# A change to a kernel

A Trainium2 kernel in raw Bass. Each change is traced through the code before it is run; then its result is given, and at the end why.

## The inputs

From the reference program:

~~~python
D_MODEL = 1024
BATCH = 1
SEQ = 512
DEPTH = 1
PLE_DIM = 256
D_MIX = D_MODEL
CONV_CH = D_MIX // 2
CONV_GROUPS = 8
CONV_WIDTH = 31
ATTN_WIDTH = D_MIX - CONV_CH
HEAD_DIM = 64
N_HEADS = ATTN_WIDTH // HEAD_DIM
ROT_DIM = HEAD_DIM // 4
ROPE_THETA = 500000.0
MOBA_BLOCK = 256
MOBA_TOPK = 3
Q_CHUNK = 16
N_GROUPS = 4
EXPERTS_PER_GROUP = 8
N_EXPERTS = N_GROUPS * EXPERTS_PER_GROUP
TOPK_IN_GROUP = 2
D_EXPERT = D_MODEL // 4
IN_COLS = 2 * CONV_CH + 3 * ATTN_WIDTH
EPS = 1e-6
kernel_name = 'hymba_conformer_moba_hmoe_block'
_drawn_inputs = setup_inputs
def setup_inputs(seed: int = 0) -> dict:
    key = jax.random.key(seed)
    ks = jax.random.split(key, 24)
    f32 = jnp.float32
    nrm = lambda k, shape, s: jax.random.normal(k, shape, f32) * s
    L = DEPTH
    return {
        'x': nrm(ks[0], (BATCH, SEQ, D_MODEL), 1.0),
        'p': nrm(ks[1], (DEPTH, BATCH, SEQ, PLE_DIM), 1.0),
        'g_mix': 1.0 + nrm(ks[2], (L, D_MODEL), 0.02),
        'w_in': nrm(ks[3], (L, D_MODEL, IN_COLS), D_MODEL ** -0.5),
        'w_dw': nrm(ks[4], (L, CONV_WIDTH, CONV_CH), CONV_WIDTH ** -0.5),
        'b_dw': nrm(ks[5], (L, CONV_CH), 0.02),
        'conv_ln_g': 1.0 + nrm(ks[6], (L, CONV_CH), 0.02),
        'conv_ln_b': nrm(ks[7], (L, CONV_CH), 0.02),
        'beta_conv': 1.0 + nrm(ks[8], (L, CONV_CH), 0.02),
        'beta_attn': 1.0 + nrm(ks[9], (L, ATTN_WIDTH), 0.02),
        'w_out': nrm(ks[10], (L, D_MIX, D_MODEL), D_MIX ** -0.5),
        'g_ffn': 1.0 + nrm(ks[11], (L, D_MODEL), 0.02),
        'w_group': nrm(ks[12], (L, D_MODEL, N_GROUPS), D_MODEL ** -0.5),
        'b_group': nrm(ks[13], (L, N_GROUPS), 0.01),
        'w_erouter': nrm(ks[14], (L, N_GROUPS, D_MODEL, EXPERTS_PER_GROUP), D_MODEL ** -0.5),
        'b_erouter': nrm(ks[15], (L, N_GROUPS, EXPERTS_PER_GROUP), 0.01),
        'w_gate': nrm(ks[16], (L, N_EXPERTS, D_MODEL, D_EXPERT), D_MODEL ** -0.5),
        'w_up': nrm(ks[17], (L, N_EXPERTS, D_MODEL, D_EXPERT), D_MODEL ** -0.5),
        'w_down': nrm(ks[18], (L, N_EXPERTS, D_EXPERT, D_MODEL), D_EXPERT ** -0.5),
        'g_ple': 1.0 + nrm(ks[19], (L, D_MODEL), 0.02),
        'w_ple_gate': nrm(ks[20], (L, D_MODEL, D_MODEL), D_MODEL ** -0.5),
        'b_ple_gate': nrm(ks[21], (L, D_MODEL), 0.02),
        'w_ple_proj': nrm(ks[22], (L, PLE_DIM, D_MODEL), PLE_DIM ** -0.5),
        'g_final': 1.0 + nrm(ks[23], (D_MODEL,), 0.02),
    }
def setup_inputs(seed=0):
    import zlib
    import numpy as np
    out = dict(_drawn_inputs(seed))
    spreads = {}
    factors = {'conv_ln_g': 10.525,
     'conv_ln_b': 11.102,
     'beta_conv': 11.3,
     'beta_attn': 10.546,
     'b_group': 31.334,
     'b_erouter': 34.079,
     'g_ple': 64.0,
     'b_ple_gate': 64.0,
     'g_final': 8.495,
     'g_ffn': 4.983}
    for name, (base, spread) in spreads.items():
        noise = np.random.default_rng([zlib.crc32(name.encode()), seed]).standard_normal(out[name].shape)
        drawn = base * np.exp(spread * noise) if base else spread * noise
        out[name] = __import__('jax').numpy.asarray(drawn.astype(out[name].dtype))
    for name, factor in factors.items():
        out[name] = (out[name] * factor).astype(out[name].dtype)
    return out
~~~

## The kernel

This version passes the check below. Parts that the changes do not touch are left out, as marked.

~~~python
from contextlib import ExitStack
import concourse.bass as bass
import concourse.mybir as mybir
import numpy as np
F32 = mybir.dt.float32
F32R = mybir.dt.float32r
I32 = mybir.dt.int32
BF16 = mybir.dt.bfloat16
ALU = mybir.AluOpType
ACT = mybir.ActivationFunctionType
AX = mybir.AxisListType
P = 128
D = 1024
S = 512
TT = S // P
DK = D // P
CH = 512
CM = CH // P
NH = 8
DH = 64
TAPS = 31
GLU2, GLU3, TURN, EARLY = 20, 34, 57, 71
TAPS_BY = (78, 85, 92, 99) + tuple(range(100, 112))
EPS = 1e-6
NG, NE, EG = 4, 32, 8
NR = NG + NE
F = 256
FK = F // P
BIG, SMALL = 96, 32
PARTS = tuple((lo, lo + SMALL, lo // BIG) for lo in range(0, P, SMALL))
FIXED = 3
SLOTS = 3
STRAIGHT = NE // 2 - 2
DOWN_PARTS = (2, 2, 4)
PAIRS = NE // 2
SORTED = PAIRS - FIXED
MIDDLE = SORTED - 0.5
LARGE = 1.0e6
MOST = PAIRS + 18
HALVES = MOST // 2
LISTS = MOST + 2
STEPS = (S - SMALL + P - 1) // P
PD = 256
PK = PD // P
NOWHERE = 4 * S
ROOTS = 3 * TT + 2
LAST_RS = 2 * TT + 2
FAR = 3.0e38
ROT, THETA = 16, 500000.0
C_ID, C_UP, C_ROT, C_IOTA = 0, P, 2 * P, 3 * P
C_MASK = 4 * P
C_COS = C_MASK + S
C_SIN = C_COS + S
C_RANK = C_SIN + S
C_GRP = C_RANK + NE
C_TOK = C_GRP + NG
C_ROW = C_TOK + 2 * TT
C_THR = C_ROW + 2 * TT
C_TWO = C_THR + STEPS
C_KEY = C_TWO + HALVES - PAIRS // 2
C_FIX = C_KEY + NE
C_WANT = C_FIX + NE
C_COL = C_WANT + NE
C_NUM = C_COL + 2
C_END = C_NUM + 4 * TT
PM = TAPS + 4
Q_BETA = CM * PM
Q_MIX, Q_FFN, Q_PLE = Q_BETA + CM, Q_BETA + CM + DK, Q_BETA + CM + 2 * DK
Q_RB = Q_BETA + CM + 3 * DK
Q_END = Q_RB + 1
def constants():
# ... lines 72 to 89 left out
    c[:, C_TOK:C_TOK + 2 * TT] = NOWHERE - np.tile(tok, (1, 2))
# ... lines 91 to 102 left out
    c[:, C_NUM + 1:C_NUM + 4 * TT:2] = NOWHERE // P - 1 - np.tile(np.arange(TT), 2)[None, :]
    return c
class Banks:
    def __init__(self, full, free):
        self.full, self.free = full, free
        self.place, self.count = {}, [0] * len(full)
    def use(self, name, bank):
        self.count[bank] += 1
        self.place[name] = (bank, self.count[bank])
    def bank(self, name):
        return self.place[name][0]
    def wait_full(self, eng, name):
        b, n = self.place[name]
        eng.wait_ge(self.full[b], n)
    def wait_free(self, eng, name):
        b, n = self.place[name]
        if n > 1:
            eng.wait_ge(self.free[b], n - 1)
    def wait_emptied(self, eng, name):
        b, n = self.place[name]
        eng.wait_ge(self.free[b], n)
# ... lines 124 to 166 left out
def build(nc, x, w_in, w_out, w_r, w_gate, w_up, w_down, w_pg, w_pp, pT, b_pg, g_final, prm, cst, out):
    ctx = ExitStack()
    with ctx:
        def sb(name, shape, dt=F32):
            return ctx.enter_context(nc.sbuf_tensor(name, shape, dt))
        def over(name, start, lo, k, n):
            return nc.alloc_sbuf_tensor_at(name, [P, k, n], F32R, offset=start + 4 * lo)
        def sem(name):
            return ctx.enter_context(nc.semaphore(name))
        rows_d = nc.dram_tensor("rows_d", [S, D], F32).ap()
        x1_d = nc.dram_tensor("x1_d", [S, D], F32).ap()
        y_d = nc.dram_tensor("y_d", [2 * S, D], F32).ap()
        bias_d = nc.dram_tensor("bias_d", [NR, 1], F32).ap()
# ... lines 180 to 205 left out
        lg = sb("lg", [P, TT, NR])
        rt = sb("rt", [P, 8, TT, NE])
        hot = sb("hot", [P, 2, TT, NE])
        sm = sb("sm", [P, 8, TT])
# ... lines 210 to 226 left out
        ycur = sb("ycur", [P, 2], I32)
        def ar(lo, n):
            return arena[:, lo:lo + n]
        ident = c[:, C_ID:C_ID + P]
# ... lines 231 to 249 left out
        U = S + TAPS - 1
# ... lines 251 to 253 left out
        free = 5120
        cmp8 = rt[:, 1, 0, 0:2 * TT * STEPS].rearrange("p (j g) -> p j g", j=2 * TT)
        passhot = ar(free, 2 * TT * LISTS).rearrange("p (j g) -> p j g", j=2 * TT)
        numhot = ar(free + 2 * TT * LISTS, 4 * TT * LISTS).rearrange("p (j a g) -> p j a g", j=2 * TT, a=2)
# ... lines 258 to 264 left out
        flat = [wring[:, s].rearrange("p a n -> p (a n)") for s in range(2)]
        win = [flat[i // 3][:, (i % 3) * 4096:(i % 3 + 1) * 4096].rearrange("p (k n) -> p k n", k=DK)
               for i in (0, 1, 3, 0, 2)]
        woc = flat[1][:, 4096:8192].rearrange("p (m n) -> p m n", m=CM)
# ... lines 269 to 288 left out
        def raw_to(r):
            m = 2 * (r // 4) + r % 2
            return (qT if r % 4 < 2 else kT)[:, m, :]
        def slot_of(n):
            return n % SLOTS if n < STRAIGHT else (STRAIGHT % SLOTS, (STRAIGHT + 1) % SLOTS)[n % 2]
        def aside(n, a):
            return isinstance(n, int) and n == SLOTS and a == 0
        def up_aside():
            return xs[:].rearrange("p t n -> p (t n)").rearrange("p (w k n) -> p w k n", w=2, k=DK)
        def up_w(w, a):
            words = wring[:, w, a, 0:4096] if w < 2 else (mix[:, 0:4096], ar(10240, 4096))[a]
            return words.rearrange("p (w k n) -> p w k n", w=2, k=DK)
        def dn_w(w, a):
            words = wring[:, w, a, 4096:6144] if w < 2 else ar(8192, FK * D)
            return words.rearrange("p (k n) -> p k n", k=FK)
        def dn_cols(w, a, k, half):
            cols = slice(half * 512, (half + 1) * 512)
            if (w, a) != (2, 1):
                return dn_w(w, a)[:, k, cols]
            if (k, half) == (1, 1):
                return lnr[:, :]
            return c[:, C_MASK + k * D + half * 512:C_MASK + k * D + (half + 1) * 512]
        pb = [ctx.enter_context(nc.psum_tensor(f"bank{i}", [P, 512], F32)) for i in range(8)]
        banks = Banks([sem(f"bank_full{i}") for i in range(8)], [sem(f"bank_free{i}") for i in range(8)])
        plan_banks(banks)
        def bk(name):
            return pb[banks.bank(name)]
        def filled(ins, name):
            ins.then_inc(banks.full[banks.bank(name)], 1)
        def emptied(ins, name):
            ins.then_inc(banks.free[banks.bank(name)], 1)
        x_loaded = [sem(f"x_loaded{t}") for t in range(TT)]
        x_again = sem("x_again")
        hT_hi_ready = sem("hT_hi_ready")
        win_hi_ready = [sem(f"win_hi_ready{i}") for i in range(5)]
        win_lo_ready = [sem(f"win_lo_ready{i}") for i in range(5)]
        win_loaded = [sem(f"win_loaded{i}") for i in range(5)]
        woc_loaded, woa_loaded = sem("woc_loaded"), sem("woa_loaded")
        ident_loaded = sem("ident_loaded")
        const_loaded = sem("const_loaded")
        wr_loaded = sem("wr_loaded")
        eps_set = sem("eps_set")
        prm_loaded = sem("prm_loaded")
        ple_loaded = sem("ple_loaded")
        x1_stored, x1_loaded = sem("x1_stored"), sem("x1_loaded")
        aside_loaded = sem("aside_loaded")
        pg_loaded = [sem(f"pg_loaded{h}") for h in range(2)]
        bias_loaded = sem("bias_loaded")
        last_loaded = sem("last_loaded")
        pads_set = sem("pads_set")
        root_ready = sem("root_ready")
        xn_ready = sem("xn_ready")
        tap_done = sem("tap_done")
        rows_taken = [sem(f"rows_taken{g}") for g in range(2)]
        turned = sem("turned")
        rows_back = [sem(f"rows_back{g}") for g in range(2)]
        sq_added = sem("sq_added")
        csq_added = sem("csq_added")
        wr_scaled = sem("wr_scaled")
# ... lines 348 to 406 left out
        out_stored = sem("out_stored")
        def wait(eng, s, v):
            if not isinstance(v, int) or v > 0:
                eng.wait_ge(s, v)
        def number(eng, ap, least, most):
            return eng.value_load(ap, min_val=least, max_val=most)
        def all_passes(eng, one):
            for s in range(2):
                one(s, s, 0)
            eng.wait_ge(plan_ready, 1)
            half = number(eng, halves[0:1, 0:1], PAIRS // 2, HALVES)
            with eng.Fori(1, half) as i:
                for s in range(2):
                    one(2 * i + s, s, i)
            return half
        block = ctx.enter_context(nc.Block())
        @block.sync
        def _(sp):
            for t in range(TT):
                sp.dma_start(xs[:, t, :], x[t * P:(t + 1) * P, :]).then_inc(x_loaded[t], 16)
            w_in_k = w_in.rearrange("(p k) n -> p k n", k=DK)
            for i in (0, 1, 2, 4):
                sp.dma_start(win[i], w_in_k[:, :, i * 512:(i + 1) * 512]).then_inc(win_loaded[i], 16)
            sp.dma_start(c[:, P:C_MASK], cst[:, P:C_MASK]).then_inc(const_loaded, 16)
            sp.dma_start(c[:, C_MASK:C_END], cst[:, C_MASK:C_END]).then_inc(const_loaded, 16)
            sp.dma_start(wr[:], w_r.rearrange("(p k) n -> p k n", k=DK)).then_inc(wr_loaded, 16)
            banks.wait_full(sp, ("val", CM - 1))
            sp.dma_start(win[3], w_in_k[:, :, 3 * 512:4 * 512]).then_inc(win_loaded[3], 16)
            def take_rows(g):
                if g == 0:
                    banks.wait_emptied(sp, ("val", CM - 1))
                for j in range(4):
                    banks.wait_emptied(sp, ("raw", 4 * g + j))
                    for hh in range(2):
                        sp.dma_start(rows16[g][32 * j + ROT * hh:32 * j + ROT * (hh + 1), :],
                                     raw_to(4 * g + j)[hh * DH:hh * DH + ROT, :]).then_inc(rows_taken[g], 16)
            def put_rows(g):
                sp.wait_ge(turned, 2 * g + 2)
                for j in range(4):
                    for hh in range(2):
                        sp.dma_start(raw_to(4 * g + j)[hh * DH:hh * DH + ROT, :],
                                     rows16[g][32 * j + ROT * hh:32 * j + ROT * (hh + 1), :]).then_inc(rows_back[g], 16)
            take_rows(0)
            put_rows(0)
            sp.wait_ge(prm_loaded, 16)
            sp.dma_start(bias_d, pr[0:NR, Q_RB:Q_RB + 1]).then_inc(rbias_stored, 16)
            banks.wait_full(sp, ("v", TT - 1))
            sp.dma_start(woc, w_out[0:CH, :].rearrange("(m p) n -> p m n", p=P)).then_inc(woc_loaded, 16)
# ... lines 455 to 460 left out
            def expert(g, a):
                if isinstance(g, int) and g < FIXED:
                    return 2 * g + a
                return number(sp, order[0:1, bass.ds(g, 1), a], 0, NE - 1)
            def load_up(w, n, a):
                for i, src in enumerate((w_gate, w_up)):
                    sp.dma_start(up_w(w, a)[:, i],
                                 src[bass.ds(expert(n, a), 1)].rearrange("e (p k) n -> p (e k) n", k=DK)
                                 ).then_inc(up_loaded[w], 16)
            def load_down(w, n, a):
                src = w_down[bass.ds(expert(n, a), 1)].rearrange("e (p k) n -> p (e k) n", k=FK)
                if (w, a) != (2, 1):
                    sp.dma_start(dn_w(w, a), src).then_inc(dn_loaded[w], 16)
                    return
                sp.dma_start(c[:, C_MASK:C_MASK + D], src[:, 0, :]).then_inc(dn_loaded[w], 16)
                sp.dma_start(c[:, C_MASK + D:C_MASK + D + 512], src[:, 1, 0:512]).then_inc(dn_loaded[w], 16)
                sp.dma_start(lnr[:, :], src[:, 1, 512:D]).then_inc(dn_loaded[w], 16)
# ... lines 478 to 507 left out
            def reload(n, w, last):
                sp.wait_ge(up_done, last + 1)
                sp.sem_inc(sp_go, 1)
                for a in range(2):
                    if not aside(n, a):
                        load_up(w, n, a)
                sp.wait_ge(down_done, last + 1)
                sp.sem_inc(sp_go, 1)
                for a in range(2):
                    load_down(w, n, a)
# ... lines 518 to 565 left out
        def _(pool):
            for m in range(CM):
                cols = slice(m * P, (m + 1) * P)
                for j in range(2):
                    pool.wait_ge(win_hi_ready[j], m + 1)
                    pool.tensor_tensor(win_lo[j][:, :, cols], win[j][:, :, cols], win_hi[j][:, :, cols].bitcast(F32),
                                       ALU.subtract).then_inc(win_lo_ready[j], 1)
            def split_mix(w, whole, m):
                pool.wait_ge(mix_hi_ready[w], m + 1)
                pool.tensor_tensor(mix_lo[w][:, m, :], whole[:, m, :], mix_hi[w][:, m, :].bitcast(F32),
                                   ALU.subtract).then_inc(mix_lo_ready[w], 1)
# ... lines 577 to 593 left out
            def gather(n, s, h):
                wait(pool, xgT_full, n - 1)
                pool.sem_inc(pool_go, 1)
                wait(pool, gathered[s], 16 * h)
                pool.sem_inc(pool_go, 1)
                pool.tensor_copy(tcur[:, s:s + 1], tlist[:, 0, bass.ds(n, 1)]).then_inc(tcur_ready, 1)
                pool.wait_ge(tcur_ready, n - 1)
                pool.sem_inc(pool_go, 1)
                pool.indirect_dma_start(xg[:, s, :], None, rows_d,
                                        bass.IndirectOffsetOnAxis(ap=tcur[:, s:s + 1], axis=0),
                                        bounds_check=S - 1, oob_is_err=False).then_inc(gathered[s], 16)
            def scatter(n, s, h):
                pool.wait_ge(ya_ready, n + 1)
                pool.sem_inc(pool_go, 1)
                pool.wait_ge(yd_ready, n + 1)
                pool.sem_inc(pool_go, 1)
                wait(pool, y_stored[s], 16 * h)
                pool.sem_inc(pool_go, 1)
                pool.tensor_copy(ycur[:, s:s + 1], tlist[:, 1, bass.ds(n, 1)]).then_inc(ycur_ready, 1)
                pool.wait_ge(ycur_ready, n + 1)
                pool.sem_inc(pool_go, 1)
                pool.indirect_dma_start(y_d, bass.IndirectOffsetOnAxis(ap=ycur[:, s:s + 1], axis=0), yb[:, s, :], None,
                                        bounds_check=2 * S - 1, oob_is_err=False).then_inc(y_stored[s], 16)
            pool.wait_ge(xg_cleared, 1)
            pool.wait_ge(first_ready, 1)
            for s in range(2):
                pool.indirect_dma_start(xg[:, s, :], None, rows_d,
                                        bass.IndirectOffsetOnAxis(ap=tfirst[:, s:s + 1], axis=0),
                                        bounds_check=S - 1, oob_is_err=False).then_inc(gathered[s], 16)
# ... lines 623 to 627 left out
                    gather(2 * i + s, s, i)
                    scatter(2 * i + s - 2, s, i - 1)
            before = number(pool, halves[0:1, 1:2], PAIRS // 2 - 1, HALVES - 1)
            gather(2 * before + 2, 0, before + 1)
            for s in range(2):
                scatter(2 * before + s, s, before)
        @block.scalar
        def _(act):
            act.dma_start(c[:, 0:P], cst[:, 0:P]).then_inc(ident_loaded, 16)
            act.dma_start(pr[:], prm).then_inc(prm_loaded, 16)
            act.wait_ge(eps_set, 1)
            act.activation(unused[:], eps[:], ACT.Sqrt)
            def mean_root(which, t, unused):
                act.activation(unused, xs[:, t, :], ACT.Square, accum_out=sq[:, which, t:t + 1]).then_inc(root_ready, 1)
                act.wait_ge(root_ready, 2 * (which * TT + t) + 1)
                act.activation(ss[:, which, t:t + 1], sq[:, which, t:t + 1], ACT.Sqrt, scale=1.0 / D, bias=eps[:]).then_inc(root_ready, 1)
            for t in range(TT):
                act.wait_ge(x_loaded[t], 16)
                mean_root(0, t, junk0)
            act.wait_ge(prm_loaded, 16)
            def split_in(i, m):
                if m == 0:
                    act.wait_ge(win_loaded[i], 16)
                cols = slice(m * P, (m + 1) * P)
                act.activation(win_hi[i][:, :, cols], win[i][:, :, cols], ACT.Copy).then_inc(win_hi_ready[i], 1)
            split_in(0, 0)
            for k in range(DK):
                banks.wait_full(act, ("x", k))
                act.activation(hT_hi[:, k, :], bk(("x", k))[:], ACT.Copy,
                               scale=pr[:, Q_MIX + k:Q_MIX + k + 1]).then_inc(hT_hi_ready, 1)
            for m in range(CM):
                for i in range(2):
                    if m + i > 0:
                        split_in(i, m)
            for m in range(CM):
                banks.wait_full(act, ("gate", m))
                emptied(act.activation(sg[:, m, :], bk(("gate", m))[:], ACT.Sigmoid), ("gate", m))
                for i in (2, 4):
                    split_in(i, m)
            def raw_out(r):
                banks.wait_full(act, ("raw", r))
                emptied(act.activation(raw_to(r), bk(("raw", r))[:], ACT.Copy), ("raw", r))
            def split_out(w, m):
                gain = (m * PM + TAPS + 3, Q_BETA + m)[w]
                act.activation(wo_hi[w][:, m, :], (woc, woa)[w][:, m, :], ACT.Copy,
                               scale=pr[:, gain:gain + 1]).then_inc(wo_hi_ready[w], 1)
# ... lines 674 to 681 left out
            def exps(u_):
                i, b = u_ % TT, u_ % 2
                n = P * (i + 1)
                for hh in range(2):
                    banks.wait_emptied(act, ("score", u_, hh))
                    act.activation(prob[:, u_ % 4, hh, 0:n], prob[:, u_ % 4, hh, 0:n], ACT.Exp, scale=-1.0,
                                   bias=nmax[:, b, hh:hh + 1], accum_out=psum_p[:, b, hh:hh + 1]).then_inc(exp_ready, 1)
            def probs_out(u_):
                n = P * (u_ % TT + 1)
                if u_ >= 2:
                    mb, ib = (u_ - 2) // TT, (u_ - 2) % TT
                    if ib == TT - 1:
                        banks.wait_full(act, ("attn", mb))
                    else:
                        act.wait_ge(attended, mb * (TT - 1) + ib + 1)
                for hh in range(2):
                    banks.wait_full(act, ("probT", u_, hh))
                    emptied(act.activation(probT[:, u_ % 2, hh, 0:n], bk(("probT", u_, hh))[:, 0:n], ACT.Copy), ("probT", u_, hh))
            def attn_out(m):
                banks.wait_full(act, ("attn", m))
                attn = bk(("attn", m))
                act.activation(mix_hi[1][:, m, :], attn[:], ACT.Copy).then_inc(mix_hi_ready[1], 1)
                act.activation(sqa[:, m, :], attn[:], ACT.Square).then_inc(sqa_ready, 1)
                emptied(act.activation(mixa[:, m, :], attn[:], ACT.Copy), ("attn", m))
            units = CM * TT
            for u_ in range(units + 2):
# ... lines 708 to 715 left out
                if u_ >= 2:
                    probs_out(u_ - 2)
                if u_ % TT == 3 and u_ > TT:
                    attn_out(u_ // TT - 1)
            attn_out(CM - 1)
# ... lines 721 to 750 left out
            def ple_out(q):
                banks.wait_full(act, ("ple", q))
                emptied(act.activation(plep[:, q // 2, (q % 2) * 512:(q % 2 + 1) * 512], bk(("ple", q))[:], ACT.Copy),
                        ("ple", q))
# ... lines 755 to 761 left out
            act.wait_ge(exp_in, 1)
            act.activation(rt[:, 0, :, 0:NG], rt[:, 0, :, 0:NG], ACT.Exp).then_inc(exp_out, 1)
            act.wait_ge(exp_in, 2)
            act.activation(sm[:, 6, :], sm[:, 6, :], ACT.Exp).then_inc(exp_out, 1)
            act.wait_ge(xgT_full, 1)
            for k in range(DK):
# ... lines 768 to 771 left out
            def one(n, s, h):
                act.wait_ge(up_done, n + 1)
                wait(act, hid_ready, n - 1)
                act.activation(sil[:, s, :], pb[2 + s][:, 0:F], ACT.Silu).then_inc(sil_ready, 1)
                act.wait_ge(hidT_full, n + 1)
                wait(act, down_done, n - 1)
                act.activation(hidT[:, s], pb[4 + s][:, 0:F].rearrange("p (k t) -> p k t", k=FK), ACT.Copy).then_inc(hidT_ready, 1)
                act.wait_ge(down_done, n + 1)
                wait(act, y_stored[s], 16 * h)
                act.activation(yb[:, s, 0:512], pb[6][:], ACT.Copy).then_inc(ya_ready, 1)
            half = all_passes(act, one)
            def split_gate(h):
                act.wait_ge(pg_loaded[h], 16)
                for k in range(DK):
                    act.activation(wpg_hi[h][:, k, :], wpg[h][:, k, :], ACT.Copy,
                                   scale=pr[:, Q_PLE + k:Q_PLE + k + 1]).then_inc(whi_ready, 1)
# ... lines 788 to 798 left out
            def square_out(q):
                half, t = q // TT, q % TT
                act.wait_ge(x3_ready, 2 * (q + 1))
                wait(act, squared, q)
                act.activation(junk[:, 0:512], xs[:, t, half * 512:(half + 1) * 512], ACT.Square, scale=1.0 / 32,
                               accum_out=sqh[:, half, t:t + 1]).then_inc(squared, 1)
            def final_root_of(t):
                act.wait_ge(half_ready, 1)
                act.wait_ge(squared, TT + t + 1)
                act.activation(ss[:, 3, t:t + 1], sqh[:, 1, t:t + 1], ACT.Sqrt, bias=sq[:, 3, t:t + 1]).then_inc(final_root, 1)
# ... lines 809 to 816 left out
        def _(dve):
# ... lines 818 to 822 left out
            rsn = [0]
            def recip(out_ap, in_ap):
                dve.reciprocal(out_ap, in_ap).then_inc(rs_ready, 1)
                rsn[0] += 1
                dve.wait_ge(rs_ready, rsn[0])
            def permuted(ap):
                return ap.rearrange("p (n k) -> p k n", k=DK)
            def inverse(which, t):
                dve.wait_ge(root_ready, 2 * (which * TT + t) + 2)
                recip(rs[:, which, t:t + 1], ss[:, which, t:t + 1])
            def normal_rows(which, t):
                inverse(which, t)
                scaled_rows(which, t)
            def scaled_rows(which, t):
                dve.tensor_scalar(xn[:, t], permuted(xs[:, t, :]), rs[:, which, t:t + 1], None, ALU.mult).then_inc(xn_ready, 1)
            for t in range(TT):
                normal_rows(0, t)
# ... lines 840 to 846 left out
            def glu(m):
                banks.wait_full(dve, ("val", m))
                banks.wait_emptied(dve, ("gate", m))
                if m == 0:
                    dve.wait_ge(pads_set, 4)
                emptied(dve.tensor_tensor(u[:, m, TAPS - 1:U], bk(("val", m))[:], sg[:, m, :], ALU.mult), ("val", m))
            def taps(lo, hi):
                for n in range(lo, hi):
                    j, mm = n % (2 * TAPS) // 2, 2 * (n // (2 * TAPS)) + n % 2
# ... lines 856 to 865 left out
            def turn(g):
                banks.wait_full(dve, ("rot", g))
                emptied(dve.tensor_tensor(rows_sin[g], bk(("rot", g))[:], c[:, C_SIN:C_SIN + S], ALU.mult), ("rot", g))
                dve.tensor_tensor(rows16[g], rows16[g], c[:, C_COS:C_COS + S], ALU.mult).then_inc(turned, 1)
                banks.wait_emptied(dve, ("rot", g))
                dve.wait_ge(turned, 2 * g + 1)
                dve.tensor_tensor(rows16[g], rows16[g], rows_sin[g], ALU.add).then_inc(turned, 1)
            def split_in(i, m):
                cols = slice(m * P, (m + 1) * P)
                dve.wait_ge(win_hi_ready[i], m + 1)
                dve.tensor_tensor(win_lo[i][:, :, cols], win[i][:, :, cols], win_hi[i][:, :, cols].bitcast(F32),
                                  ALU.subtract).then_inc(win_lo_ready[i], 1)
# ... lines 878 to 902 left out
            def split_out(w, m):
                gain = (m * PM + TAPS + 3, Q_BETA + m)[w]
                dve.wait_ge(wo_hi_ready[w], m + 1)
                dve.scalar_tensor_tensor(out=wo_lo[w][:, m, :], in0=(woc, woa)[w][:, m, :], scalar=pr[:, gain:gain + 1],
                                         in1=wo_hi[w][:, m, :].bitcast(F32), op0=ALU.mult,
                                         op1=ALU.subtract).then_inc(wo_lo_ready[w], 1)
            def scores(u_):
                i, b = u_ % TT, u_ % 2
                n = P * (i + 1)
                for hh in range(2):
                    banks.wait_full(dve, ("score", u_, hh))
                    if u_ >= 4 and hh == 0:
                        banks.wait_full(dve, ("probT", u_ - 4, 1))
                    ins = nc.vector.tensor_tensor_reduce(out=prob[:, u_ % 4, hh, 0:n], in0=bk(("score", u_, hh))[:, 0:n],
                                                         in1=c[:, C_MASK + S - n:C_MASK + S], scale=-1.0 / 8, scalar=FAR,
                                                         op0=ALU.add, op1=ALU.min, accum_out=nmax[:, b, hh:hh + 1])
                    emptied(ins, ("score", u_, hh))
            def normalise(u_):
                i, b = u_ % TT, u_ % 2
                n = P * (i + 1)
                dve.wait_ge(exp_ready, 2 * u_ + 2)
                dve.reciprocal(pinv[:, b, :], psum_p[:, b, :]).then_inc(pinv_ready, 1)
                dve.wait_ge(pinv_ready, u_ + 1)
                for hh in range(2):
                    dve.tensor_scalar(prob[:, u_ % 4, hh, 0:n], prob[:, u_ % 4, hh, 0:n], pinv[:, b, hh:hh + 1], None,
                                      ALU.mult).then_inc(prob_ready, 1)
            def add_scaled(name, w, q):
                t, half = q // 2, q % 2
                cols = xs[:, t, half * 512:(half + 1) * 512]
                banks.wait_full(dve, name)
                emptied(dve.scalar_tensor_tensor(out=cols, in0=bk(name)[:], scalar=grs[:, w, t:t + 1], in1=cols,
                                                 op0=ALU.mult, op1=ALU.add), name)
# ... lines 935 to 974 left out
            def columns_out(t):
                banks.wait_full(dve, ("h2", t, 0))
                emptied(dve.tensor_copy(hT[:, 0:4, t * P:(t + 1) * P], bk(("h2", t, 0))[:].rearrange("p (k n) -> p k n", k=4)),
                        ("h2", t, 0))
            def logits_out(t):
                banks.wait_full(dve, "logit")
                return dve.scalar_tensor_tensor(out=lg[:, t, :], in0=bk("logit")[:, t * NR:(t + 1) * NR], scalar=rs[:, 1, t:t + 1],
                                                in1=bias_row, op0=ALU.mult, op1=ALU.add)
            for q in range(2 * TT):
                t, half = q // 2, q % 2
                add_scaled(("outc", q), 0, q)
                banks.wait_emptied(dve, ("outc", q))
                if half == 0 and t >= 1:
                    columns_out(t - 1)
                    normal_rows(1, t - 1)
            columns_out(TT - 1)
            inverse(1, TT - 1)
            assert rsn[0] == LAST_RS
            n = [0]
            def step(ins):
                n[0] += 1
                ins.then_inc(rstep, 1)
                dve.wait_ge(rstep, n[0])
            def wide(ap, k):
                return ap.rearrange("p (t n) -> p t n", n=1).broadcast_to([P, TT, k])
            def table(col, k):
                return c[:, col:col + k].rearrange("p (a n) -> p a n", a=1).broadcast_to([P, TT, k])
            def first_hot(out_ap, in_ap, top, scratch, weights, k):
                step(dve.tensor_tensor(scratch, in_ap, wide(top, k), ALU.is_equal))
                step(dve.tensor_tensor(scratch, scratch, table(weights, k), ALU.mult))
                step(dve.tensor_reduce(sm[:, 0, :], scratch, AX.X, ALU.max))
                step(dve.tensor_tensor(out_ap, scratch, wide(sm[:, 0, :], k), ALU.is_equal))
            dve.wait_ge(rbias_loaded, 16)
            for t in range(TT):
                ins = logits_out(t)
            emptied(ins, "logit")
            banks.wait_emptied(dve, "logit")
            grp = lg[:, :, 0:NG]
            step(dve.tensor_reduce(sm[:, 1, :], grp, AX.X, ALU.max))
            dve.tensor_tensor(rt[:, 0, :, 0:NG], grp, wide(sm[:, 1, :], NG), ALU.subtract).then_inc(exp_in, 1)
            first_hot(rt[:, 1, :, 0:NG], grp, sm[:, 1, :], rt[:, 2, :, 0:NG], C_GRP, NG)
            step(dve.tensor_scalar(rt[:, 2, :, 0:NG], rt[:, 1, :, 0:NG], -1.0, FAR, ALU.add, ALU.mult))
            for t in range(TT):
                ins = dve.tensor_tensor(
                    rt[:, 3, t, :].rearrange("p (g e) -> p g e", g=NG), lg[:, t, NG:NR].rearrange("p (g e) -> p g e", g=NG),
                    rt[:, 2, t, 0:NG].rearrange("p (g e) -> p g e", e=1).broadcast_to([P, NG, EG]), ALU.add)
            step(ins)
            step(dve.tensor_reduce(sm[:, 2, :], rt[:, 3], AX.X, ALU.max))
            first_hot(hot[:, 0], rt[:, 3], sm[:, 2, :], rt[:, 4], C_RANK, NE)
            step(dve.tensor_scalar(rt[:, 4], hot[:, 0], -FAR, None, ALU.mult))
            step(dve.tensor_tensor(rt[:, 5], rt[:, 3], rt[:, 4], ALU.add))
            step(dve.tensor_reduce(sm[:, 3, :], rt[:, 5], AX.X, ALU.max))
            first_hot(hot[:, 1], rt[:, 5], sm[:, 3, :], rt[:, 4], C_RANK, NE)
            dve.tensor_tensor(chose[:], hot[:, 0], hot[:, 1], ALU.add).then_inc(chosen, 1)
            dve.tensor_tensor(sm[:, 6, :], sm[:, 3, :], sm[:, 2, :], ALU.subtract).then_inc(exp_in, 1)
            def over8(ap, k):
                return ap.rearrange("p (j n) -> p j n", n=1).broadcast_to([P, 2 * TT, k])
            def table8(col, k):
                return c[:, col:col + k].rearrange("p (a n) -> p a n", a=1).broadcast_to([P, 2 * TT, k])
            hot8 = hot[:].rearrange("p k t n -> p (k t) n")
            rt8 = rt[:, 4:6].rearrange("p k t n -> p (k t) n")
            R, X, H, KEY, RANK, FAR_END, SIDE, OVER, T0 = (by8[:, i, :] for i in range(9))
            def over_tokens(row):
                return row.rearrange("p (a n) -> p a n", a=1).broadcast_to([P, 2 * TT, NE])
            def chosen_value(out8, row):
                step(dve.tensor_tensor(rt8, hot8, over_tokens(row), ALU.mult))
                step(dve.tensor_reduce(out8, rt8, AX.X, ALU.add))
            zero = NE // 2
            tokens, tokens_col = bk("count")[:, 0:NE], bk("count")[0:NE, NE:NE + 1]
            rank, rank_col = bk("sort")[:, 0:NE], bk("sort")[0:NE, NE:NE + 1]
            key, above, at = (rt[0:NE, 3, i, :] for i in range(3))
            behind, reach = rt[:, 2, 0, :], rt[:, 2, 1, :]
            thr = rt[:, 7].rearrange("p t n -> p (t n)").rearrange("p (e j) -> p e j", e=NE)
            def taken(row):
                return hot8[:, :, row:2 * 2:2]
            odd, inside = SIDE, rt[:, 7, 0, 0:4 * TT].rearrange("p (j a) -> p j a", a=2)
            inside4 = rt[:, 7, 1, :].rearrange("p (j a b) -> p j a b", a=2, b=2)
            step(dve.tensor_tensor(inside, taken(0), taken(1), ALU.add))
            step(dve.tensor_tensor(inside4, inside.rearrange("p j (a b) -> p j a b", b=1).broadcast_to([P, 2 * TT, 2, 2]),
                                   c[:, C_NUM:C_NUM + 4 * TT].rearrange("p (j a b) -> p j a b", a=1, b=2
                                                                        ).broadcast_to([P, 2 * TT, 2, 2]), ALU.mult))
            step(dve.tensor_reduce(odd, taken(1), AX.X, ALU.add))
            banks.wait_full(dve, "rank")
            emptied(dve.tensor_tensor(
                rt[:, 4:6].rearrange("p k t n -> p k (t n)"), hot[:].rearrange("p k t n -> p k (t n)"),
                bk("rank")[:, 0:TT * NE].rearrange("p (a n) -> p a n", a=1).broadcast_to([P, 2, TT * NE]), ALU.mult), "rank")
            banks.wait_emptied(dve, "rank")
            step(dve.tensor_reduce(R, rt8, AX.X, ALU.add))
            step(dve.scalar_tensor_tensor(out=X, in0=odd, scalar=float(BIG - SMALL), in1=R, op0=ALU.mult, op1=ALU.add))
            step(dve.scalar_tensor_tensor(out=KEY, in0=odd, scalar=float(SMALL), in1=X, op0=ALU.mult, op1=ALU.add))
            step(dve.tensor_scalar(X, X, float(BIG), None, ALU.is_lt))
            dve.tensor_tensor(number4[:].rearrange("p j a b -> p j (a b)"), rt[:, 7, 1, :].rearrange("p (j n) -> p j n", j=2 * TT),
                              over8(X, 4), ALU.mult).then_inc(first_in, 1)
            dve.tensor_tensor(onehot0[:], table8(C_IOTA, P), over8(KEY, P), ALU.is_equal).then_inc(first_in, 1)
            banks.wait_full(dve, "count")
            dve.scalar_tensor_tensor(out=key_col[0:NE, 0:1], in0=tokens_col, scalar=float(NE), in1=c[0:NE, C_COL:C_COL + 1],
# ... lines 1071 to 1073 left out
            dve.wait_ge(key_in, 1)
            dve.tensor_scalar(above, key, key_col[0:NE, 0:1], None, ALU.is_lt).then_inc(key_in, 1)
            dve.wait_ge(first_full, 1)
            step(dve.tensor_scalar(tblock[:], pb[5][:, 1:4:2], -float(P), float(NOWHERE), ALU.mult, ALU.add))
            dve.tensor_tensor(tfirst[:], tblock[:], pb[5][:, 0:4:2], ALU.subtract).then_inc(first_ready, 1)
            banks.wait_full(dve, "sort")
            step(dve.tensor_copy(key_col[0:NE, 1:2], rank_col))
            dve.tensor_scalar(at, c[0:NE, C_WANT:C_WANT + NE], key_col[0:NE, 1:2], None, ALU.is_equal).then_inc(owner_in, 1)
            step(dve.tensor_scalar(behind, rank, MIDDLE, None, ALU.is_gt))
            emptied(dve.scalar_tensor_tensor(out=reach, in0=behind, scalar=float(BIG - SMALL), in1=tokens, op0=ALU.mult,
                                             op1=ALU.add), "count")
# ... lines 1085 to 1090 left out
            banks.wait_emptied(dve, "count")
            step(dve.tensor_tensor(thr, reach.rearrange("p (e j) -> p e j", j=1).broadcast_to([P, NE, STEPS]),
                                   c[:, C_THR:C_THR + STEPS].rearrange("p (e j) -> p e j", e=1).broadcast_to([P, NE, STEPS]),
                                   ALU.is_gt))
            step(dve.tensor_reduce(scan[:, 0, zero:], thr, AX.X, ALU.add))
# ... lines 1096 to 1101 left out
            chosen_value(FAR_END, scan[:, 1, zero - 1:zero - 1 + NE])
            step(dve.tensor_scalar(SIDE, RANK, MIDDLE, None, ALU.is_gt))
            step(dve.scalar_tensor_tensor(out=R, in0=SIDE, scalar=float(BIG - SMALL), in1=R, op0=ALU.mult, op1=ALU.add))
            step(dve.tensor_tensor(cmp8, over8(R, STEPS), table8(C_THR, STEPS), ALU.is_ge))
            step(dve.tensor_reduce(X, cmp8, AX.X, ALU.add))
            dve.tensor_scalar(T0, RANK, -1.0, PAIRS - 0.5 + MIDDLE, ALU.mult, ALU.add).then_inc(key_in, 1)
            step(dve.tensor_scalar(OVER, X, 0.5, None, ALU.is_gt))
            dve.wait_ge(key_in, 3)
            step(dve.scalar_tensor_tensor(out=RANK, in0=RANK, scalar=float(FIXED), in1=T0, op0=ALU.add, op1=ALU.min))
# ... lines 1111 to 1122 left out
            step(dve.tensor_tensor(numhot[:, :, 1, :], passhot, over8(c[:, C_ROW:C_ROW + 2 * TT], LISTS), ALU.mult))
            dve.tensor_tensor(onehot, table8(C_IOTA, P), over8(KEY, P), ALU.is_equal).then_inc(list_in, 1)
            step(dve.tensor_tensor(
                ended, c[0:1, C_IOTA:C_IOTA + MOST - PAIRS].rearrange("p (n e) -> p n e", e=1).broadcast_to([1, MOST - PAIRS, NE]),
# ... lines 1127 to 1134 left out
            dve.tensor_scalar(halves[:, 1:2], fewer[:, more:more + 1], float(PAIRS // 2 - 1), None, ALU.add)
            dve.tensor_scalar(halves[:, 0:1], fewer[:, more:more + 1], float(PAIRS // 2), None, ALU.add).then_inc(plan_ready, 1)
            dve.wait_ge(list_full, 1)
            dve.tensor_scalar(tlist[:].rearrange("p a g -> p (a g)"), pb[5][:, 8:8 + 2 * LISTS], -1.0, float(NOWHERE), ALU.mult,
                              ALU.add).then_inc(list_ready, 1)
            def shares():
                dve.wait_ge(exp_out, 2)
                step(dve.tensor_reduce(sm[:, 4, :], rt[:, 0, :, 0:NG], AX.X, ALU.add))
                step(dve.tensor_scalar(sm[:, 5, :], sm[:, 6, :], 1.0, None, ALU.add))
                step(dve.tensor_tensor(sm[:, 4, :], sm[:, 4, :], sm[:, 5, :], ALU.mult))
                step(dve.reciprocal(gw[:, 0, :], sm[:, 4, :]))
                step(dve.tensor_tensor(gw[:, 1, :], gw[:, 0, :], sm[:, 6, :], ALU.mult))
            def x_out(n_, s):
                dve.wait_ge(xgT_full, n_ + 1)
                wait(dve, up_done, n_ - 1)
                for kh in range(2):
                    dve.tensor_tensor(
                        xgT[:, s, 4 * kh:4 * kh + 4, :], pb[kh][:].rearrange("p (k n) -> p k n", k=4),
                        pr[:, Q_FFN + 4 * kh:Q_FFN + 4 * kh + 4].rearrange("p (k n) -> p k n", n=1).broadcast_to([P, 4, P]),
                        ALU.mult).then_inc(xgT_ready, 1)
            def one(n_, s, h):
                dve.wait_ge(sil_ready, n_ + 1)
                wait(dve, hidT_full, n_ - 1)
                dve.tensor_tensor(hid[:, s], sil[:, s, :].rearrange("p (n k) -> p k n", k=FK),
                                  pb[2 + s][:, F:2 * F].rearrange("p (n k) -> p k n", k=FK), ALU.mult).then_inc(hid_ready, 1)
                x_out(n_ + 1, 1 - s)
                dve.wait_ge(down_done, n_ + 1)
                wait(dve, y_stored[s], 16 * h)
                dve.tensor_copy(yb[:, s, 512:D], pb[7][:]).then_inc(yd_ready, 1)
            def first_then_shares(n_, s, h):
                one(n_, s, h)
                if isinstance(n_, int) and n_ == 1:
                    shares()
            half = all_passes(dve, first_then_shares)
            def split_gate(h):
                for k in range(DK):
                    dve.wait_ge(whi_ready, h * DK + k + 1)
                    dve.scalar_tensor_tensor(out=wpg_lo[h][:, k, :], in0=wpg[h][:, k, :], scalar=pr[:, Q_PLE + k:Q_PLE + k + 1],
                                             in1=wpg_hi[h][:, k, :].bitcast(F32), op0=ALU.mult,
                                             op1=ALU.subtract).then_inc(wlo_ready, 1)
# ... lines 1175 to 1194 left out
            def final_out(t):
                if t == 0:
                    dve.wait_ge(last_loaded, 16)
                dve.wait_ge(final_root, t + 1)
                recip(rs[:, 3, t:t + 1], ss[:, 3, t:t + 1])
                for cols in (slice(0, 512), slice(512, D)):
                    dve.scalar_tensor_tensor(out=xn_rows[:, t, cols], in0=xs[:, t, cols], scalar=rs[:, 3, t:t + 1],
                                             in1=gfin[:, cols], op0=ALU.mult, op1=ALU.mult).then_inc(o_ready, 1)
            x3 = 0
            for q in range(2 * TT):
# ... lines 1205 to 1220 left out
                if q == TT:
                    dve.wait_ge(squared, TT)
                    dve.tensor_scalar(sq[:, 3, :], sqh[:, 0, :], EPS, None, ALU.add).then_inc(half_ready, 1)
                if q > TT:
                    final_out(t - 1)
            final_out(TT - 1)
        @block.tensor
        def _(pe):
# ... lines 1229 to 1253 left out
            def project_raw(r):
                project(("raw", r), 2 if r % 4 < 2 else 3, 2 * (r // 4) + r % 2)
            def rotate(g):
                banks.wait_free(pe, ("rot", g))
                if g == 0:
                    pe.wait_ge(const_loaded, 32)
                pe.wait_ge(rows_taken[g], 16 * 8)
                filled(pe.matmul(bk(("rot", g))[:], c[:, C_ROT:C_ROT + P], rows16[g], start=True, stop=True), ("rot", g))
            def values(t):
                banks.wait_free(pe, ("v", t))
                parts = ((hT_hi, win_hi[4]), (hT_lo, win_hi[4]), (hT_hi, win_lo[4]))
                for j, (h, w) in enumerate(parts):
                    if t == 0 and j != 1:
                        pe.wait_ge((win_hi_ready, None, win_lo_ready)[j][4], CM)
                    for k in range(DK):
                        ins = pe.matmul(bk(("v", t))[:], h[:, k, t * P:(t + 1) * P], w[:, k, :],
                                        start=(j == 0 and k == 0), stop=(j == 2 and k == DK - 1))
                filled(ins, ("v", t))
# ... lines 1272 to 1277 left out
            def channel_sum(name, src):
                banks.wait_free(pe, name)
                for t in range(TT):
                    ins = pe.matmul(bk(name)[:, t:t + 1], src[:, t * P:(t + 1) * P], ones[:, 0:1], start=True, stop=True)
                filled(ins, name)
            def mean_of(name, src):
                banks.wait_free(pe, name)
                for m in range(CM):
                    ins = pe.matmul(bk(name)[:], mean_w[:], src[:, m, :], start=(m == 0), stop=(m == CM - 1))
                filled(ins, name)
            def score(u_):
                m, i = u_ // TT, u_ % TT
                n = P * (i + 1)
                if i == 0 and m % 2 == 0:
                    pe.wait_ge(rows_back[m // 2], 16 * 8)
                for hh in range(2):
                    name = ("score", u_, hh)
                    banks.wait_free(pe, name)
                    rows = slice(hh * DH, (hh + 1) * DH)
                    filled(pe.matmul(bk(name)[:, 0:n], qT[rows, m, i * P:(i + 1) * P], kT[rows, m, 0:n],
                                     start=True, stop=True), name)
            def transpose_probs(u_):
                m, i, b = u_ // TT, u_ % TT, u_ % 4
                for hh in range(2):
                    name = ("probT", u_, hh)
                    pe.wait_ge(prob_ready, 2 * u_ + hh + 1)
                    banks.wait_free(pe, name)
                    for j in range(i + 1):
                        ins = pe.transpose(bk(name)[:, j * P:(j + 1) * P], prob[:, b, hh, j * P:(j + 1) * P], ident)
                    filled(ins, name)
            def attend(u_):
# ... lines 1309 to 1322 left out
                else:
                    ins.then_inc(attended, 1)
            def out_part(name, w, q, lo, hi):
                t, half = q // 2, q % 2
                if lo == 0:
# ... lines 1328 to 1353 left out
            def turn_rows(t):
                for half in range(2):
                    banks.wait_emptied(pe, ("outc", 2 * t + half))
                rows = xs[:, t, :].rearrange("p (n k) -> p k n", k=DK)
                for kh in range(2):
                    name = ("h2", t, kh)
                    banks.wait_free(pe, name)
                    for k in range(4):
                        ins = pe.transpose(bk(name)[:, k * P:(k + 1) * P], rows[:, 4 * kh + k, :], ident)
                    filled(ins, name)
            def logits(t):
                if t == 0:
                    banks.wait_free(pe, "logit")
                    pe.wait_ge(wr_scaled, 1)
                for k in range(DK):
                    if k % 4 == 0:
                        banks.wait_emptied(pe, ("h2", t, k // 4))
                    ins = pe.matmul(bk("logit")[:, t * NR:(t + 1) * NR], hT[:, k, t * P:(t + 1) * P], wr[:, k, :],
                                    start=(k == 0), stop=(k == DK - 1))
                if t == TT - 1:
                    filled(ins, "logit")
# ... lines 1375 to 1399 left out
            def keep_busy(times):
                for _ in range(times):
                    pe.transpose(pb[6][:, 0:P], ident, ident)
# ... lines 1403 to 1435 left out
            def lists():
                pe.wait_ge(list_in, 1)
                for j in range(2 * TT):
                    ins = pe.matmul(pb[5][:, 8:8 + 2 * LISTS], onehot[:, j, :], numhot[:, j].rearrange("p a g -> p (a g)"),
                                    start=(j == 0), stop=(j == 2 * TT - 1))
                ins.then_inc(list_full, 1)
            def turn_tokens(n, s, h):
                wait(pe, xgT_ready, 2 * n)
                pe.wait_ge(gathered[s], 16 * h + 16)
                for k in range(DK):
                    ins = pe.transpose(pb[k // 4][:, k % 4 * P:(k % 4 + 1) * P], xg[:, s, k * P:(k + 1) * P], ident)
                ins.then_inc(xgT_full, 1)
            def one(n, s, h, w, loads):
                pe.wait_ge(xgT_ready, 2 * (n + 1))
                wait(pe, hid_ready, n - 1)
                pe.wait_ge(up_loaded[w], 64 * loads - (32 if w == 0 and not (isinstance(n, int) and n < SLOTS) else 0))
                if aside(n, 0):
                    pe.wait_ge(aside_loaded, 32)
# ... lines 1454 to 1490 left out
            def ple(q):
                t, half = q // 2, q % 2
                banks.wait_free(pe, ("ple", q))
                for k in range(PK):
                    ins = pe.matmul(bk(("ple", q))[:], pTs[:, k, t * P:(t + 1) * P], wpp[:, k, half * 512:(half + 1) * 512],
                                    start=(k == 0), stop=(k == PK - 1))
                filled(ins, ("ple", q))
# ... lines 1498 to 1515 left out
            def turn_x2(t):
                pe.wait_ge(x2_ready, 2 * (t + 1))
                for kh in range(2):
                    name = ("x2", t, kh)
                    banks.wait_free(pe, name)
                    for k in range(4):
                        cols = slice((4 * kh + k) * P, (4 * kh + k + 1) * P)
                        ins = pe.transpose(bk(name)[:, k * P:(k + 1) * P], xs[:, t, cols], ident)
                    filled(ins, name)
# ... lines 1525 to 1534 left out
def kernel(x, p, g_mix, w_in, w_dw, b_dw, conv_ln_g, conv_ln_b, beta_conv, beta_attn, w_out, g_ffn, w_group, b_group,
# ... lines 1536 to 1553 left out
    args = [nc.dram_tensor(name, v.shape, mybir.dt.from_np(v.dtype), kind="ExternalInput").ap() for name, v in arrays.items()]
    out = nc.dram_tensor("out_rows", (S, D), F32, kind="ExternalOutput").ap()
# ... lines 1556 to 1559 left out
~~~

## The check

Each version is built for the chip and then run in the instruction-level simulator with its race detector on. The run must end, and the outputs must be finite and agree with the reference within bounds. A version can fail by a data race, a semaphore race, a deadlock, NaN or inf, wrong values, a read of memory that it has not written, or a refusal by the build. The simulator fills memory that was never written with NaN and refuses most reads of bytes that still belong to an earlier tile.

## Change 1, to the kernel above

~~~diff
--- before.py
+++ after.py
@@ -323,6 +323,7 @@
         win_hi_ready = [sem(f"win_hi_ready{i}") for i in range(5)]
         win_lo_ready = [sem(f"win_lo_ready{i}") for i in range(5)]
         win_loaded = [sem(f"win_loaded{i}") for i in range(5)]
+        win_rest = [sem(f"win_rest{i}") for i in range(2)]
         woc_loaded, woa_loaded = sem("woc_loaded"), sem("woa_loaded")
         ident_loaded = sem("ident_loaded")
         const_loaded = sem("const_loaded")
@@ -425,7 +426,10 @@
             for t in range(TT):
                 sp.dma_start(xs[:, t, :], x[t * P:(t + 1) * P, :]).then_inc(x_loaded[t], 16)
             w_in_k = w_in.rearrange("(p k) n -> p k n", k=DK)
-            for i in (0, 1, 2, 4):
+            for lo, loaded in ((0, win_loaded), (256, win_rest)):
+                for i in range(2):
+                    sp.dma_start(win[i][:, :, lo:lo + 256], w_in_k[:, :, i * 512 + lo:i * 512 + lo + 256]).then_inc(loaded[i], 16)
+            for i in (2, 4):
                 sp.dma_start(win[i], w_in_k[:, :, i * 512:(i + 1) * 512]).then_inc(win_loaded[i], 16)
             sp.dma_start(c[:, P:C_MASK], cst[:, P:C_MASK]).then_inc(const_loaded, 16)
             sp.dma_start(c[:, C_MASK:C_END], cst[:, C_MASK:C_END]).then_inc(const_loaded, 16)
@@ -648,6 +652,8 @@
             def split_in(i, m):
                 if m == 0:
                     act.wait_ge(win_loaded[i], 16)
+                if m == 2 and i < 2:
+                    act.wait_ge(win_rest[i], 16)
                 cols = slice(m * P, (m + 1) * P)
                 act.activation(win_hi[i][:, :, cols], win[i][:, :, cols], ACT.Copy).then_inc(win_hi_ready[i], 1)
             split_in(0, 0)
@@ -999,11 +1005,11 @@
                 return ap.rearrange("p (t n) -> p t n", n=1).broadcast_to([P, TT, k])
             def table(col, k):
                 return c[:, col:col + k].rearrange("p (a n) -> p a n", a=1).broadcast_to([P, TT, k])
-            def first_hot(out_ap, in_ap, top, scratch, weights, k):
+            def first_hot(out_ap, in_ap, top, scratch, weights, k, same=ALU.is_equal):
                 step(dve.tensor_tensor(scratch, in_ap, wide(top, k), ALU.is_equal))
                 step(dve.tensor_tensor(scratch, scratch, table(weights, k), ALU.mult))
                 step(dve.tensor_reduce(sm[:, 0, :], scratch, AX.X, ALU.max))
-                step(dve.tensor_tensor(out_ap, scratch, wide(sm[:, 0, :], k), ALU.is_equal))
+                step(dve.tensor_tensor(out_ap, scratch, wide(sm[:, 0, :], k), same))
             dve.wait_ge(rbias_loaded, 16)
             for t in range(TT):
                 ins = logits_out(t)
@@ -1012,17 +1018,16 @@
             grp = lg[:, :, 0:NG]
             step(dve.tensor_reduce(sm[:, 1, :], grp, AX.X, ALU.max))
             dve.tensor_tensor(rt[:, 0, :, 0:NG], grp, wide(sm[:, 1, :], NG), ALU.subtract).then_inc(exp_in, 1)
-            first_hot(rt[:, 1, :, 0:NG], grp, sm[:, 1, :], rt[:, 2, :, 0:NG], C_GRP, NG)
-            step(dve.tensor_scalar(rt[:, 2, :, 0:NG], rt[:, 1, :, 0:NG], -1.0, FAR, ALU.add, ALU.mult))
+            first_hot(rt[:, 1, :, 0:NG], grp, sm[:, 1, :], rt[:, 2, :, 0:NG], C_GRP, NG, ALU.not_equal)
             for t in range(TT):
-                ins = dve.tensor_tensor(
-                    rt[:, 3, t, :].rearrange("p (g e) -> p g e", g=NG), lg[:, t, NG:NR].rearrange("p (g e) -> p g e", g=NG),
-                    rt[:, 2, t, 0:NG].rearrange("p (g e) -> p g e", e=1).broadcast_to([P, NG, EG]), ALU.add)
+                ins = dve.scalar_tensor_tensor(
+                    out=rt[:, 3, t, :].rearrange("p (g e) -> p g e", g=NG),
+                    in0=rt[:, 1, t, 0:NG].rearrange("p (g e) -> p g e", e=1).broadcast_to([P, NG, EG]), scalar=-FAR,
+                    in1=lg[:, t, NG:NR].rearrange("p (g e) -> p g e", g=NG), op0=ALU.mult, op1=ALU.add)
             step(ins)
             step(dve.tensor_reduce(sm[:, 2, :], rt[:, 3], AX.X, ALU.max))
             first_hot(hot[:, 0], rt[:, 3], sm[:, 2, :], rt[:, 4], C_RANK, NE)
-            step(dve.tensor_scalar(rt[:, 4], hot[:, 0], -FAR, None, ALU.mult))
-            step(dve.tensor_tensor(rt[:, 5], rt[:, 3], rt[:, 4], ALU.add))
+            step(dve.scalar_tensor_tensor(out=rt[:, 5], in0=hot[:, 0], scalar=-FAR, in1=rt[:, 3], op0=ALU.mult, op1=ALU.add))
             step(dve.tensor_reduce(sm[:, 3, :], rt[:, 5], AX.X, ALU.max))
             first_hot(hot[:, 1], rt[:, 5], sm[:, 3, :], rt[:, 4], C_RANK, NE)
             dve.tensor_tensor(chose[:], hot[:, 0], hot[:, 1], ALU.add).then_inc(chosen, 1)
~~~

### Trace

1. Hunks in the diff's order.
 - A list `win_rest` of two semaphores is added.
 - On SP, the loads of `win[0]` and `win[1]` become four half loads. Columns 0:256 count on `win_loaded[i]`, columns 256:512 on `win_rest[i]`. Loads 2 and 4 stay whole.
 - On Activation, `split_in` waits for `win_rest[i]` at m == 2 for i < 2.
 - On Vector, `first_hot` takes a last compare operation `same`.
 - The group mask becomes inverted in `rt[:, 1]`. The `tensor_scalar` into `rt[:, 2]` goes, and the four adds into `rt[:, 3, t]` become `scalar_tensor_tensor`.
 - The two steps that made `rt[:, 5]` through `rt[:, 4]` become one.

2. Bytes of the half loads. `win[0]` is `flat[0][:, 0:4096]` seen as [128, 8, 512], and `win[1]` is the next 4096 words. The halves are [128, 8, 256] on both sides. The source columns are 0:256 and 512:768, then 256:512 and 768:1024. Together they cover exactly what the two whole loads covered. Each run is 1024 bytes, so there are 1024 runs over 16 engines, 64 each, far below the 65,535 limit. Each destination starts at partition 0 with 128 partitions in dim 0.

3. Do two loads in flight share a semaphore? The four half loads use `win_loaded[0]`, `win_loaded[1]`, `win_rest[0]`, `win_rest[1]`, one increment of 16 each. The Trainium skill (DMA: Bandwidth & Descriptors) states that only the full 16 shows that all data landed. Each wait is for 16 on a semaphore with one DMA, so no partial count from another DMA can meet it.

4. Does each Activation read follow its load? The order is `split_in(0, 0)`, then (1,0), (0,1), (1,1), (0,2), (1,2), (0,3), (1,3).
 - (0,0) waits for `win_loaded[0]` and reads columns 0:128. (0,1) reads 128:256, still inside the first half.
 - (1,0) waits for `win_loaded[1]`.
 - (0,2) waits for `win_rest[0]` and reads 256:384. (1,2) waits for `win_rest[1]`. (0,3) and (1,3) read 384:512 after those waits on the same queue.
 - For i = 2 and 4 the new condition is false and the whole load is waited for at m == 0.
 No read comes before its bytes.

5. Can the GpSimd reader run ahead? It does `pool.wait_ge(win_hi_ready[j], m + 1)` and reads `win[j][:, :, cols]`. At m = 2 this needs the third increment of `win_hi_ready[j]`, attached to the activation that ran after the `win_rest[j]` wait. That carries the load's completion over. At m = 1 the value 2 shows columns 128:256, whose half was waited for. While that read runs, the second half may still be arriving in columns 256:512. The strided patterns interleave but share no byte: runs of 128 words inside 0:256 against runs at 256 and above in each row of 512.

6. Can the reload of the region overtake the second half? `win[3]` is the same words as `win[0]`, loaded after `banks.wait_full(sp, ("val", CM - 1))`. The body of `project` is left out. For channel block 3 to be right, its bank must depend on `win_hi` and `win_lo` of block 3, which exist only after `win_rest` waits on Activation and reads by GpSimd. Any ordering of the old reads against this reload carries the new load with it. The raw-weight readers in print for i = 0 and 1 are Activation and GpSimd only; Vector's `split_in` waits for `win_hi_ready[i]` whatever i it gets.

7. Can the new waits deadlock? SP issues all four half loads right after the x loads, with no wait before them. Activation's wait at (0,2) therefore depends on nothing from Activation. The semaphore total is partly left out; two more are a small addition to it.

8. Group mask values. In `first_hot`, the scratch is equal-to-top times weight, and `sm[:, 0]` its maximum. With `not_equal`, the chosen group gives 0 and the other three give 1. Before, `rt[:, 2]` was (hot - 1) * FAR, so 0 or -3e38. Now `(rt1 * -FAR) + logit` gives -0.0 + logit = logit for the chosen group, and -3e38 + logit, which rounds to -3e38, for the others. A tie is broken by the same weights. Is the result finite? -3e38 is inside fp32 (about 3.4e38) and the logit is far below its spacing, so it is.

9. Order of the new instruction. It reads `rt[:, 1]`, written by the last `step` of `first_hot`, which waits for `rstep`. `lg` was emptied and waited for earlier. The four writes to `rt[:, 3, t]` are disjoint, and `step(ins)` on the last is followed by the reduction, with the last instruction's completion on the in-order Vector queue as before. `rt[:, 0]`, which Activation exponentiates meanwhile, is not touched.

10. Operand form. in0 is [128, 4, 8] with free steps 1 and 0; out and in1 are contiguous views of 32 elements. All are SBUF fp32 starting at partition 0, so no quadrant difference arises. The scalar is an immediate float, as in `scalar=float(BIG - SMALL)`. At most two free dimensions are used. The documented form computes (in0 op0 scalar) op1 in1, the use made in `logits_out`.

11. Second choice. `(hot * -FAR) + rt3` gives logit - 3e38 for the taken expert, rt3 for the others. Can two -3e38 terms add to -inf? Only if `hot` marks a masked expert. `sm[:, 2]` is the maximum over 32 entries, eight of which are ordinary logits, so a masked entry never equals it and its scratch is 0. The winner's scratch is a positive rank if C_RANK is positive; `constants` is partly left out, but the old one-hot already needed that. No infinity arises. in0 is written and waited for by `first_hot`, and in1 by the earlier steps.

12. Who loses a written buffer? `rt[:, 2]` columns 0:4 no longer hold the penalty. Later `behind` and `reach` name rows 0 and 1 of `rt[:, 2]` and `behind` is written whole before `reach` reads it. `rt[:, 4]` is still written as scratch by both 32-wide calls, and `rt8` is written whole before its reductions. `rt[:, 1]` is now inverted; its printed later use is `cmp8`, written by `is_ge` before reduction. Some routing lines are left out, so an unseen reader cannot be excluded.

13. Counts. Two `step` calls vanish, and `step` counts with `n[0]`, so its own waits follow. No printed line waits for a fixed `rstep` value. `exp_in` still gets increments in the same order.

14. Weighing. No printed line leads to a fault. The riskiest new access is the read of columns 256:384 of `win[0]` by Activation and GpSimd, closed by `act.wait_ge(win_rest[i], 16)` and the third `win_hi_ready`. Next is the inverted mask, closed by the -0.0 + logit arithmetic. The rest of the risk lies in left-out readers. The forecast is a pass.

Verdict before the run: it passes the check (chance of passing: 92 in 100).

### Result

The version passed the check. It also gave the right result on a Trainium2 chip.

## Why change 1 passed

A near version failed with a semaphore race:

~~~text
SemaphoreRace: Activation (I-1506) waits for semaphore $132 win_loaded0 >= 16, which can be met by SP (I-86) (incremented it to 16) and also by SP (I-88) (incremented it to 32): on hardware the wait may pass after either.
~~~

From that version to this one:

~~~diff
--- before.py
+++ after.py
@@ -324,4 +324,5 @@
         win_lo_ready = [sem(f"win_lo_ready{i}") for i in range(5)]
         win_loaded = [sem(f"win_loaded{i}") for i in range(5)]
+        win_rest = [sem(f"win_rest{i}") for i in range(2)]
         woc_loaded, woa_loaded = sem("woc_loaded"), sem("woa_loaded")
         ident_loaded = sem("ident_loaded")
@@ -426,7 +427,7 @@
                 sp.dma_start(xs[:, t, :], x[t * P:(t + 1) * P, :]).then_inc(x_loaded[t], 16)
             w_in_k = w_in.rearrange("(p k) n -> p k n", k=DK)
-            for lo in (0, 256):
+            for lo, loaded in ((0, win_loaded), (256, win_rest)):
                 for i in range(2):
-                    sp.dma_start(win[i][:, :, lo:lo + 256], w_in_k[:, :, i * 512 + lo:i * 512 + lo + 256]).then_inc(win_loaded[i], 16)
+                    sp.dma_start(win[i][:, :, lo:lo + 256], w_in_k[:, :, i * 512 + lo:i * 512 + lo + 256]).then_inc(loaded[i], 16)
             for i in (2, 4):
                 sp.dma_start(win[i], w_in_k[:, :, i * 512:(i + 1) * 512]).then_inc(win_loaded[i], 16)
@@ -650,6 +651,8 @@
             act.wait_ge(prm_loaded, 16)
             def split_in(i, m):
-                if m == 0 or (m == 2 and i < 2):
-                    act.wait_ge(win_loaded[i], 16 + 16 * (m // 2))
+                if m == 0:
+                    act.wait_ge(win_loaded[i], 16)
+                if m == 2 and i < 2:
+                    act.wait_ge(win_rest[i], 16)
                 cols = slice(m * P, (m + 1) * P)
                 act.activation(win_hi[i][:, :, cols], win[i][:, :, cols], ACT.Copy).then_inc(win_hi_ready[i], 1)
~~~

The change could most easily have broken at Activation's first reads of `win[0]` and `win[1]`, because each weight block now arrives through two DMAs in flight together. Columns 0:256 count only on `win_loaded[i]` and columns 256:512 only on `win_rest[i]`. `split_in` waits for 16 on the first at m == 0 and for 16 on the second at m == 2, before it reads 256:384. GpSimd follows through the third increment of `win_hi_ready[j]`.

In the near version both halves did `.then_inc(win_loaded[i], 16)`. The message says that `win_loaded0 >= 16` can be met by I-86, which raised it to 16, and by I-88, which raised it to 32. The code issues the halves as block 0, block 1, block 0, which fits those ids. SP issued I-88 with no wait after I-86.

The deciding rule is in the message and in the Trainium skill (DMA: Bandwidth & Descriptors): when two DMAs in flight share one semaphore, the later one's early engine completions can fill the count, so 16 does not show that the first half landed. `win_rest` leaves one DMA behind each wait.

The router edit holds because `not_equal` gives 0 for the chosen group, so `scalar=-FAR` leaves its logits unchanged, while the others get a finite value near -3e38.

The trace in hindsight. The forecast was right. Step 3 decided it: one DMA of 16 per semaphore, with the shared-semaphore hazard asked by name. Step 4 tied each column range to its wait. Recounted: 128 × 8 = 1024 runs of 1024 bytes, 64 per engine, and two `step` calls fewer. Step 6 rested on the left-out body of `project`, step 7 on an incomplete semaphore total, step 11 on positive ranks from `constants`, and step 12 on left-out routing lines. The pass settles for the build and the check that the semaphores fit and that no left-out line reads the old mask wrongly; the chip run also gave the right result.

To carry over. When one load is split into several DMAs issued without a wait between them, check that no wait for a part can be met with increments of a part that it does not count, and that the first read of each later part follows that part's wait, on the reader's own engine or through an increment made after it.
